# One transformer block: windowed attention, top-k sparse attention and routed experts

A Trainium2 kernel in Tile, and a series of changes to it. Each change is traced through the code, then its result is given.

The kernel streams projection weights through SBUF pages, splits them into high and low float32r parts, and runs a windowed attention branch (`swa_*`) and a top-k sparse branch (`dsa_*`) for 512 tokens. After a first layer norm and a router, each job in `work` gathers 64 tokens for each of its experts and runs `up_proj` and, but for the last job, `down_proj`; tokens beyond an expert's 64 go into further tiles, the first of all these as job "ov" and the rest in `tc.For_i` ahead of job 15. TensorE writes eight PSUM banks, two for each of "mm", "qk", "tr" and "pv", and ScalarE and VectorE empty them. SBUF work tiles share the slots of "pg", "ms", "lg" and "pt": a slot is taken at a tile's first write and comes back after its last access. The eight parts that add a job's result into `acc` wait in `late` and are issued between the matmuls of the next job.

## The inputs

The reference program's inputs, by name, type and shape:

~~~text
x: float32 [1, 512, 1024]
w_in: float32 [1, 1024, 4552]
kv_norm_g: float32 [1, 128]
w_uv: float32 [1, 8, 128, 64]
w_branch_a: float32 [1, 512, 1024]
sinks: float32 [1, 8]
w_branch_b: float32 [1, 512, 1024]
w_out: float32 [1, 1024, 1024]
rel_bias: float32 [32, 16]
ln1_g: float32 [1, 1024]
ln1_b: float32 [1, 1024]
w_group: float32 [1, 1024, 4]
b_group: float32 [1, 4]
w_router: float32 [1, 1024, 32]
b_router: float32 [1, 32]
w_gate: float32 [1, 32, 1024, 256]
w_up: float32 [1, 32, 1024, 256]
w_down: float32 [1, 32, 256, 1024]
ln2_g: float32 [1, 1024]
ln2_b: float32 [1, 1024]
~~~

## The kernel

This version passes the check below. Parts that the changes do not touch are left out, as marked.

~~~python
import functools
import math
from contextlib import ExitStack
import concourse.bass as bass
import concourse.tile as tile
from concourse import mybir
from concourse.masks import make_identity
from concourse._compat import with_exitstack
F32 = mybir.dt.float32
F32R = mybir.dt.float32r
BF16 = mybir.dt.bfloat16
I32 = mybir.dt.int32
AF = mybir.ActivationFunctionType
ALU = mybir.AluOpType
AX = mybir.AxisListType
PSUM = bass.MemoryType.PSUM
DRAM = bass.MemoryType.DRAM
P = 128
D = 1024
T = 512
NB = 4
KC = 8
NE = 32
CAP = 64
NEG = -float(2.0 ** 100)
GONE = -3.0e38
ALPHA = 2.0 ** 0.25
LN_EPS = 1e-5
RMS_EPS = 1e-6
PAGES = 20
WARM = 14
OV_AT = 8
LOOP_AT = 15
PRE = [3, 6]
WO_PRE = {9: 8, 15: 16}
ORDER = ["k", "i0", "i1", "i2", "i3", "t0", "t1", "t2", "t3", "K", "b0", "g0", "b1", "g1", "b2", "g2", "b3", "g3",
         "q0", "q1", "q2", "q3", "g4", "q4", "g5", "q5", "g6", "q6", "g7", "q7"] + [f"g{i}" for i in range(8, 16)]
TILES = [n for n in ORDER if n[0] != "t"]
SWA_AT = "g3"
DSA_FILL = (1, 1)
@with_exitstack
def block_kernel(ctx: ExitStack, tc: tile.TileContext, xT, x, w_tm, w_in, w_uv, w_br, w_out, relb, oh,
                 kv_g, sinks, ln1_g, ln1_b, ln1_t, w_rt, b_rt, w_up, w_dn, ln2_g, ln2_b, out):
    nc = tc.nc
    const = ctx.enter_context(tc.tile_pool(name="const", bufs=1))
    dram = ctx.enter_context(tc.tile_pool(name="dram", bufs=1, space=DRAM))
    psum = ctx.enter_context(tc.tile_pool(name="psum", bufs=1, space=PSUM))
    small = ctx.enter_context(tc.tile_pool(name="small", bufs=4))
    pages = ctx.enter_context(tc.tile_pool(name="pages", bufs=1))
    def bank(tag, bufs):
        return psum.tile([P, 512], F32, name=tag, tag=tag, bufs=bufs)
    def mm_bank():
        return bank("mm", 2)
    def qk_bank():
        return bank("qk", 2)
    def tr_bank():
        return bank("tr", 2)
    def pv_bank():
        return bank("pv", 2)
    def page(dt, name):
        return pages.tile([P, 2048], dt, name=name, tag="pg", bufs=PAGES)
    def temp(dt, name, tag="ms"):
        return pages.tile([P, 512], dt, name=name, tag=tag, bufs={"ms": 4, "lg": 6, "pt": 6}[tag])
    def bcast(src, n):
        return bass.AP(tensor=src.tensor, offset=src.offset, ap=[[0, P], [1, n]])
    def split(raw, hi, lo):
        nc.scalar.activation(hi, raw, AF.Copy)
        nc.vector.tensor_sub(lo, raw, hi.bitcast(F32))
    def mm3(o, a, b, start, stop):
        nc.tensor.matmul(o, a[0], b[0], start=start, stop=False)
        nc.tensor.matmul(o, a[0], b[1], start=False, stop=False)
        nc.tensor.matmul(o, a[1], b[0], start=False, stop=stop)
    raws, tiles = {}, {}
    at = {"load": 0, "split": 0}
    def w_load_upto(n):
        while at["load"] < min(n, len(TILES) // 2):
            i = at["load"]
            raws[i] = page(F32, "wraw")
            if i == 0:
                nc.sync.dma_start(raws[i][:, 0:1024], w_in[i][:, 0:1024])
            else:
                nc.sync.dma_start(raws[i], w_in[i])
            at["load"] += 1
    def w_split_upto(n):
        while at["split"] < min(n, len(TILES)):
            i = at["split"]
            w_load_upto(i // 2 + 1)
            hl = page(F32R, "whl")
            split(raws[i // 2][:, (i % 2) * 1024:(i % 2 + 1) * 1024], hl[:, 0:1024], hl[:, 1024:2048])
            v = hl.rearrange("p (s k c) -> p s k c", s=2, k=KC)
            tiles[i] = (v[:, 0], v[:, 1])
            at["split"] += 1
# ... lines 93 to 118 left out
    def fill(n):
        for _ in range(n):
            done.add(next(steps, None))
    def need(name):
        while name not in done:
            fill(1)
    iot = const.tile([P, T], F32, name="iot")
    nc.gpsimd.iota(iot, pattern=[[1, T]], base=1, channel_multiplier=0, allow_small_or_imprecise_dtypes=True)
    part1 = const.tile([P, 1], F32, name="part1")
    nc.gpsimd.iota(part1, pattern=[[0, 1]], base=1, channel_multiplier=1, allow_small_or_imprecise_dtypes=True)
    before = const.tile([P, P], BF16, name="before")
    nc.vector.tensor_scalar(before, iot[:, 0:P], part1, None, op0=ALU.is_gt)
    ones = const.tile([P, P], BF16, name="ones")
    nc.vector.memset(ones, 1.0)
    rank4 = const.tile([P, 4], F32, name="rank4")
    nc.vector.tensor_scalar(rank4, iot[:, 0:4], -1.0, 5.0, op0=ALU.mult, op1=ALU.add)
    info = const.tile([P, NB, 16, 5], BF16, name="info")
# ... lines 136 to 138 left out
    ident = const.tile([P, P], F32, name="ident")
    make_identity(nc, ident)
    identr = const.tile([P, P], F32R, name="identr")
    nc.vector.tensor_copy(identr, ident)
    tri = const.tile([P, P], F32, name="tri")
    nc.gpsimd.memset(tri, 0.0)
    nc.gpsimd.affine_select(out=tri, in_=tri, pattern=[[-1, P]], compare_op=ALU.is_ge, fill=NEG, base=0,
                            channel_multiplier=1)
    warm = temp(BF16, "warm")
    nc.vector.memset(warm, 0.0)
    relx = small.tile([33, 16], F32, name="relx", bufs=1)
# ... lines 150 to 152 left out
    dra = dram.tile([8, 640], F32, name="dra")
    drb = dram.tile([8, 384], F32, name="drb")
    ska = dram.tile([8, P, 256], F32, name="ska")
    skb = dram.tile([8, P, 512], F32, name="skb")
# ... lines 157 to 178 left out
    kvg = const.tile([P, P], F32, name="kvg")
    nc.sync.dma_start(kvg, bcast(kv_g, P))
    snk = const.tile([P, 8], F32, name="snk")
    nc.sync.dma_start(snk, bcast(sinks, 8))
    tmraw = page(F32, "tmraw")
    nc.sync.dma_start(tmraw, w_tm)
    pgV = page(F32, "pgV")
    ckv = pgV[:, 0:512].rearrange("p (b c) -> p b c", b=NB)
    vb = pgV[:, 512:1024].rearrange("p (b c) -> p b c", b=NB)
    widx = const.tile([P, NB, 8], F32, name="widx")
    def stack_heads(src_ps, n, scale, h, dst):
        for s in range(2):
            t = dst[(2 * h + s) // 4][:, ((2 * h + s) % 4) * T:((2 * h + s) % 4) * T + n]
            src = src_ps[s * 64:(s + 1) * 64, :n]
            nc.scalar.activation(t[0:64], src, AF.Copy, scale=scale)
            nc.vector.scalar_tensor_tensor(t[64:128], src, scale, t[0:64].bitcast(F32), op0=ALU.mult,
                                           op1=ALU.subtract)
    def stack_keys(src, t, s):
        a, b = (slice(z * 64, (z + 1) * 64) for z in (s, 1 - s))
        nc.scalar.activation(t[a, 0], src, AF.Copy)
        nc.vector.tensor_sub(t[a, 1], src, t[a, 0].bitcast(F32))
        nc.sync.dma_start(t[b].bitcast(F32), t[a].bitcast(F32))
    pgA = page(F32R, "pgA")
    pgB = page(F32R, "pgB")
    kidx = pgA[:, 0:1024].rearrange("p (s t) -> p s t", s=2)
    ckvT = pgB[:, 0:1024].rearrange("p (s t) -> p s t", s=2)
    ckh = pgB[:, 1024:1536].rearrange("p (b c) -> p b c", b=NB)
    ckl = pgB[:, 1536:2048].rearrange("p (b c) -> p b c", b=NB)
    msk = {3: pgA[:, 1024:1536], 2: pgA[:, 1536:1920], 1: const.tile([P, 256], F32R, name="msk1")}
    wT = temp(F32, "wT")
    tmh = page(F32R, "tmh")
    tml = page(F32R, "tml")
    tmhv = tmh.rearrange("p (k c) -> p k c", k=KC)
    tmlv = tml.rearrange("p (k c) -> p k c", k=KC)
    qs = [page(F32R, "qs") for _ in range(2)]
    raw_kv = temp(F32, "rawkv", "lg")
    ms4 = small.tile([P, NB], F32, name="ms4", bufs=1)
    def post_k(_, ps):
        stack_keys(ps[0:64], kidx, 0)
        nc.scalar.activation(wT[64:72], ps[64:72], AF.Copy, scale=8.0 ** -0.5)
    def post_t(b, ps):
        nc.scalar.activation(raw_kv[:, b * P:(b + 1) * P], ps[:, 0:128], AF.Copy)
        nc.scalar.activation(vb[:, b], ps[:, 128:256], AF.Copy)
        sq = small.tile([P, P], F32, name="sq", bufs=1)
        nc.scalar.activation(sq, raw_kv[:, b * P:(b + 1) * P], AF.Square, accum_out=ms4[:, b:b + 1])
    post["k"] = post_k
    post["i"] = lambda i, ps: stack_heads(ps, 384, 1.0, i, qs)
    post["t"] = post_t
    need("k")
    for a, n, h in ((0, 512, 0), (512, 128, 0), (640, 384, 8)):
        pr = qk_bank()
        nc.tensor.matmul(pr[0:8, 0:n], relx[:, h:h + 8], ohp[0:33, a:a + n], start=True, stop=True)
        nc.vector.tensor_copy(rows[0:8, a:a + n], pr[0:8, 0:n])
    nc.gpsimd.dma_start(dra, rows[0:8, 0:640])
    nc.gpsimd.dma_start(drb, rows[0:8, 640:1024])
    need("i0")
# ... lines 235 to 240 left out
    def index_score(b, h):
# ... lines 242 to 247 left out
        nc.tensor.matmul(ps[:, :n], lh, kidx[:, 1, :n], start=False, stop=True)
        rl = temp(F32, "rl")
        nc.scalar.activation(rl[:, :n], ps[:, :n], AF.Relu, scale=0.125)
        if h == 0:
# ... lines 252 to 265 left out
    def topk_steps():
        for b in range(1, NB):
            acc = score[b]
            for r in range(16):
                mx = small.tile([P, 8], F32, name="mx8")
                nc.vector.max(out=mx, in_=acc)
                yield 1
                nc.vector.match_replace(out=acc, in_to_replace=mx, in_values=acc, imm_value=GONE)
                yield 1
            nc.vector.tensor_scalar(msk[b], acc, -2.0e38, NEG, op0=ALU.is_gt, op1=ALU.mult)
            yield 1
    tk = topk_steps()
    def topk(n):
        for _ in range(n):
            next(tk, 0)
    def spread(n, row, cols, sk):
        per = 2048 // n
        t = [page(F32, "bias") for _ in range(8 // per)]
        nc.scalar.dma_start(sk, bass.AP(tensor=row.tensor, offset=row.offset + P - 1,
                                        ap=[[cols, 8], [-1, P], [1, n]]))
        for j, pg in enumerate(t):
            nc.scalar.dma_start(pg.rearrange("p (h n) -> p h n", h=per),
                                sk[j * per:(j + 1) * per].rearrange("h p n -> p h n"))
        return [t[h // per][:, (h % per) * n:(h % per + 1) * n] for h in range(8)]
    tgs = []
    def post_g(i, ps):
        if i % 4 == 0:
            tgs.append(page(F32, "tg"))
        c = (i % 4) * T
        nc.scalar.activation(tgs[i // 4][:, c:c + T], ps, AF.Tanh, scale=0.5)
    kbs = []
    def post_K(_, ps):
        pgK = page(F32R, "pgK")
        for g in range(2):
            t = pgK[:, g * 1024:(g + 1) * 1024].rearrange("p (s t) -> p s t", s=2)
            stack_keys(ps[g * 64:(g + 1) * 64], t, g)
            kbs.append(t)
    qb = []
    def post_b(i, ps):
        if i % 2 == 0:
            qb.append(page(F32R, "qb"))
        stack_heads(ps, T, 0.125, i, qb)
# ... lines 308 to 312 left out
    for b in range(NB):
        nc.vector.scalar_tensor_tensor(ckv[:, b], raw_kv[:, b * P:(b + 1) * P], ms4[:, b:b + 1], kvg, op0=ALU.mult,
                                       op1=ALU.mult)
        topk(2)
# ... lines 317 to 321 left out
    nc.vector.tensor_sub(ckvT[:, 1], tp, ckvT[:, 0].bitcast(F32))
    tb_bias = spread(256, drb, 384, ska)
    while SWA_AT not in done:
        fill(1)
        topk(1)
    ybh = page(F32R, "ybh").rearrange("p (i t) -> p i t", i=4)
    ybl = page(F32R, "ybl").rearrange("p (i t) -> p i t", i=4)
    def swa_logits(b):
        n = P if b == 0 else 2 * P
        per = 512 // n
        m8 = small.tile([P, 8], F32, name="m8")
        Ls = []
        for c in range(8 // per):
            psq = qk_bank()
            L = temp(F32, "Lb", "lg")
            for ii in range(per):
                h = c * per + ii
                o = psq[:, ii * n:(ii + 1) * n]
                lh = qb[h // 4][:, (h % 4) * T + b * P:(h % 4) * T + (b + 1) * P]
                ks = slice((b + 1) * P - n, (b + 1) * P)
                nc.tensor.matmul(o, lh, kbs[h // 4][:, 0, ks], start=True, stop=False)
                nc.tensor.matmul(o, lh, kbs[h // 4][:, 1, ks], start=False, stop=True)
            for ii in range(per):
                h = c * per + ii
                Ls.append(L[:, ii * n:(ii + 1) * n])
                nc.vector.tensor_tensor_reduce(Ls[h], psq[:, ii * n:(ii + 1) * n], tb_bias[h][:, 256 - n:], 1.0,
                                               snk[:, h:h + 1], ALU.add, ALU.max, m8[:, h:h + 1])
            fill(1)
            topk(1)
        return Ls, m8
    def swa_probs(b, Ls, m8):
        s8 = small.tile([P, 8], F32, name="s8a")
        nm = small.tile([P, 8], F32, name="nm")
        nc.vector.tensor_scalar(nm, m8, -1.0, None, op0=ALU.mult)
        se = small.tile([P, 8], F32, name="se")
        nc.vector.tensor_add(se, nm, snk)
        for h in range(8):
            nc.scalar.activation(Ls[h], Ls[h], AF.Exp, bias=nm[:, h:h + 1], accum_out=s8[:, h:h + 1])
        nc.scalar.activation(se, se, AF.Exp)
        nc.vector.tensor_add(s8, s8, se)
        nc.vector.reciprocal(s8, s8)
        for h in range(8):
            nc.scalar.activation(Ls[h], Ls[h], AF.Copy, scale=s8[:, h:h + 1])
    def swa_out(b, Ls):
        n = P if b == 0 else 2 * P
        py = pv_bank()
        parts = [(s, g) for s in range(n // P) for g in range(2)]
        pts = {}
        def turn(s, g):
            tp = tr_bank()
            for i in range(4):
                nc.tensor.transpose(tp[:, i * P:(i + 1) * P], Ls[g * 4 + i][:, s * P:(s + 1) * P], ident)
            pt = temp(F32, "ptb", "pt")
            if g == 0:
                nc.scalar.activation(pt, tp, AF.Copy)
            else:
                nc.vector.tensor_copy(pt, tp)
            pts[s, g] = pt
        turn(*parts[0])
        for x in range(len(parts)):
            if x + 1 < len(parts):
                turn(*parts[x + 1])
            fill(1)
# ... lines 385 to 393 left out
    def post_q(h, o):
        if h % 2 == 0:
            ql[h // 2] = page(F32R, "ql").rearrange("p (h s t) -> p h s t", h=2, s=2)
        t = ql[h // 2][:, h % 2]
        nc.scalar.activation(t[:, 0], o, AF.Copy, scale=sc)
        nc.vector.scalar_tensor_tensor(t[:, 1], o, sc, t[:, 0].bitcast(F32), op0=ALU.mult, op1=ALU.subtract)
    post["q"] = post_q
    lg = {0: swa_logits(0)}
    swa_probs(0, *lg[0])
    for b in range(NB):
        if b + 1 < NB:
            lg[b + 1] = swa_logits(b + 1)
            swa_probs(b + 1, *lg[b + 1])
        fill(1)
        topk(2)
        swa_out(b, lg.pop(b)[0])
    topk(200)
    ta_bias = spread(512, dra, 640, skb)
    yah = page(F32R, "yah").rearrange("p (i t) -> p i t", i=4)
    yal = page(F32R, "yal").rearrange("p (i t) -> p i t", i=4)
    split(ckv, ckh, ckl)
    def dsa_logits(h):
        t = ql[h // 2][:, h % 2]
        La, Lb_, Lc = (temp(F32, "La", "lg") for _ in range(3))
        Ls = {0: La[:, 0:128], 1: La[:, 128:384], 2: Lb_[:, 0:384], 3: Lc}
        m4 = small.tile([P, 4], F32, name="ma4")
        for b in range(NB):
            n = (b + 1) * P
            c0 = P if b == 1 else 0
            if b != 1:
                psq = qk_bank()
            o = psq[:, c0:c0 + n]
            tq = slice(b * P, (b + 1) * P)
            nc.tensor.matmul(o, t[:, 0, tq], ckvT[:, 0, :n], start=True, stop=False)
            nc.tensor.matmul(o, t[:, 0, tq], ckvT[:, 1, :n], start=False, stop=False)
            if b:
                nc.tensor.matmul(o, identr, msk[b], start=False, stop=False)
            nc.tensor.matmul(o, t[:, 1, tq], ckvT[:, 0, :n], start=False, stop=True)
            nc.vector.tensor_tensor_reduce(Ls[b], o, ta_bias[h][:, T - n:], 1.0, -3.0e38, ALU.add, ALU.max,
                                           m4[:, b:b + 1])
            if b:
                fill(DSA_FILL[0])
        s4 = small.tile([P, 4], F32, name="sa4")
        nm = small.tile([P, 4], F32, name="nma")
        nc.vector.tensor_scalar(nm, m4, -1.0, None, op0=ALU.mult)
        for b in range(NB):
            nc.scalar.activation(Ls[b], Ls[b], AF.Exp, bias=nm[:, b:b + 1], accum_out=s4[:, b:b + 1])
        nc.vector.reciprocal(s4, s4)
        for b in range(NB):
            if b < 2:
                nc.vector.tensor_scalar(Ls[b], Ls[b], s4[:, b:b + 1], None, op0=ALU.mult)
            else:
                nc.scalar.activation(Ls[b], Ls[b], AF.Copy, scale=s4[:, b:b + 1])
        return Ls
    wuv = pgV[:, 1024:1536].rearrange("p (h d) -> p h d", h=8)
    nc.scalar.dma_start(wuv, w_uv.rearrange("p (h d) -> p h d", h=8))
    oTs = {}
    def dsa_out(h, Ls):
        po = pv_bank()
        grps = ((0,), (1,), (2, 3))
        pts = {}
        def turn(g):
            tp = tr_bank()
            w = 0
            for s in g:
                for b in range(s, NB):
                    nc.tensor.transpose(tp[:, w:w + P], Ls[b][:, s * P:(s + 1) * P], ident)
                    w += P
            ph, pl = temp(F32R, "ptah", "pt"), temp(F32R, "ptal", "pt")
            nc.scalar.activation(ph[:, :w], tp[:, :w], AF.Copy)
            nc.vector.tensor_sub(pl[:, :w], tp[:, :w], ph[:, :w].bitcast(F32))
            pts[g] = (ph, pl)
        turn(grps[0])
        for x in range(3):
# ... lines 468 to 472 left out
            for s in grps[x]:
                n = (NB - s) * P
                mm3(po[:, s * P:], (ckh[:, s], ckl[:, s]), (ph[:, c:c + n], pl[:, c:c + n]), s == 0, s == 3)
                c += n
        oT = temp(F32, "oT")
        nc.scalar.activation(oT, po, AF.Copy)
        oTs[h] = oT
    def dsa_up(i):
        pu = pv_bank()
        for s in range(2):
            nc.tensor.matmul(pu[s * 64:(s + 1) * 64], wuv[:, 2 * i + s], oTs[2 * i + s], start=True, stop=True)
        nc.scalar.activation(yah[:, i], pu, AF.Copy)
        nc.vector.tensor_sub(yal[:, i], pu, yah[:, i].bitcast(F32))
    need("q0")
    lg = {0: dsa_logits(0)}
    for h in range(8):
        if h + 1 < 8:
            need(f"q{h + 1}")
            lg[h + 1] = dsa_logits(h + 1)
        if h and h % 2 == 0:
            dsa_up(h // 2 - 1)
        dsa_out(h, lg.pop(h))
    fill(2)
    dsa_up(3)
# ... lines 497 to 500 left out
    def br_prep(j):
        if j < 8:
            if j % 2 == 0:
                braws[j // 2] = page(F32, "braw")
                nc.sync.dma_start(braws[j // 2], w_br[j // 2])
            bhl = page(F32R, "bhl")
            split(braws[j // 2][:, (j % 2) * 1024:(j % 2 + 1) * 1024], bhl[:, 0:1024], bhl[:, 1024:2048])
            bhls[j] = bhl.rearrange("p (z s k c) -> p z s k c", z=2, s=2, k=4)
    woraw = {}
    def wo_load(i):
        woraw[i] = page(F32, "woraw")
        nc.sync.dma_start(woraw[i], w_out[i])
    def wo_prep(i):
        hi, lo = page(F32R, "woh"), page(F32R, "wol")
        raw = woraw.pop(i)
        for z in range(2):
            c = slice(z * 1024, (z + 1) * 1024)
            split(raw[:, c], hi[:, c], lo[:, c])
        for k in range(KC):
            wo[i, k] = (hi[:, k * 256:(k + 1) * 256], lo[:, k * 256:(k + 1) * 256])
# ... lines 521 to 525 left out
    def load_pieces(n):
        for e, q in pieces[loaded["n"]:n]:
            t = page(F32, "wexp")
            if q < 2:
                nc.sync.dma_start(t, w_up[e, q])
                ups.setdefault(e, []).append(t)
            else:
                nc.sync.dma_start(t, w_dn[e])
                dns[e] = t
        loaded["n"] = max(n, loaded["n"])
    sel = const.tile([P, NB, NE], BF16, name="sel")
    wts = const.tile([P, NB, NE], F32, name="wts")
    key = const.tile([P, NB, NE], F32, name="key")
    lgt = const.tile([P, NB, 36], F32, name="lgt")
    lgm = const.tile([P, NB, NE], F32, name="lgm")
    tops = const.tile([P, 2, NB], F32, name="tops")
    wrt = const.tile([P, KC, 36], F32, name="wrt")
    nc.sync.dma_start(wrt, w_rt.rearrange("p (k c) -> p k c", k=KC))
    ln1c = const.tile([P, 2, KC], F32, name="ln1c")
    nc.sync.dma_start(ln1c, ln1_t.rearrange("p (z k) -> p z k", z=2))
    cst = const.tile([P, 2, 36], F32, name="cst")
    def route_consts():
        brt = temp(F32, "brt")[:, 0:36]
        nc.sync.dma_start(brt, bcast(b_rt, 36))
        bw = temp(F32, "bw")[:, 0:KC * 36].rearrange("p (k c) -> p k c", k=KC)
# ... lines 551 to 601 left out
    def stats(z, st, q):
        nc.vector.bn_stats(st[:, q], z[:, q * T:(q + 1) * T])
    def deviation(st, eps):
        mv = small.tile([P, 2], F32, name="mv")
        nc.vector.bn_aggr(mv, st)
        rs = small.tile([P, 1], F32, name="rs")
        nc.vector.tensor_scalar(rs, mv[:, 1:2], eps, None, op0=ALU.add)
        nc.scalar.activation(rs, rs, AF.Sqrt)
        nc.vector.reciprocal(rs, rs)
        return mv, rs
    def normalise(z, mv, rs):
        sh = small.tile([P, 1], F32, name="sh")
        nc.vector.scalar_tensor_tensor(sh, mv[:, 0:1], -1.0, rs, op0=ALU.mult, op1=ALU.mult)
        nc.scalar.activation(z, z, AF.Identity, scale=rs, bias=sh)
    def scale_shift(z, mv, rs, g, shared=False):
        for q in range(2):
            c = slice(q * T, (q + 1) * T)
            e = nc.gpsimd if shared and q else nc.vector
            if shared:
                e.tensor_mul(z[:, c], z[:, c], g[:, c])
                e.tensor_add(z[:, c], z[:, c], g[:, D + q * T:D + (q + 1) * T])
            else:
                e.scalar_tensor_tensor(z[:, c], z[:, c], mv[:, 0:1], g[:, c], op0=ALU.subtract, op1=ALU.mult)
                e.scalar_tensor_tensor(z[:, c], z[:, c], rs, g[:, D + q * T:D + (q + 1) * T], op0=ALU.mult,
                                       op1=ALU.add)
    plg = qk_bank()[:, 0:NB * 36].rearrange("p (b c) -> p b c", b=NB)
    xts = {}
    def router_turn(b, q):
        tp = tr_bank()
        for k in range(2):
            c = (q * 2 + k) * P
            nc.tensor.transpose(tp[:, k * P:(k + 1) * P], acc[b][:, c:c + P], ident)
        xt = temp(F32, "x1T")
        nc.scalar.activation(xt[:, 0:256], tp[:, 0:256], AF.Copy)
        xts[b, q] = xt
    def router_part(b, q):
        xt = xts.pop((b, q))
        for k in range(2):
            nc.tensor.matmul(plg[:, b], xt[:, k * P:(k + 1) * P], wrt[:, q * 2 + k],
                             start=(b == 0 and q == 0 and k == 0), stop=(q == 3 and k == 1), skip_group_check=True)
    def route(b, mv, rs):
        r = small.tile([P, 4], F32, name="rr", bufs=2)
# ... lines 644 to 649 left out
        gv = small.tile([P, 4], F32, name="gv", bufs=2)
# ... lines 651 to 656 left out
        mx = small.tile([P, 16], F32, name="mx16", bufs=2)
# ... lines 658 to 660 left out
        s32 = small.tile([P, NE], F32, name="s32", bufs=2)
# ... lines 662 to 664 left out
    def queue(b):
        pp = qk_bank()
        for bb in range(b):
            nc.tensor.matmul(pp[:, 0:NE], ones, sel[:, bb], start=(bb == 0), stop=False)
        nc.tensor.matmul(pp[:, 0:NE], before, sel[:, b], start=(b == 0), stop=True)
        nc.vector.scalar_tensor_tensor(key[:, b], pp[:, 0:NE], 1.0, sel[:, b], op0=ALU.add, op1=ALU.mult)
    def route_weights():
        eg = small.tile([P, NB, 4], F32, name="eg", bufs=1)
# ... lines 673 to 676 left out
        r = small.tile([P, 2, NB], F32, name="wr", bufs=1)
# ... lines 678 to 683 left out
        wp = small.tile([P, NB, 16], F32, name="wp", bufs=1)
# ... lines 685 to 689 left out
    tok = const.tile([P, 16], F32, name="tok")
    wsl = const.tile([P, 16], F32, name="wsl")
    idx = const.tile([P, 16], I32, name="idx")
    def slots(i0, i1):
        pi = qk_bank()
        for i in range(i0, i1):
            G = temp(BF16, "G")[:, 0:T].rearrange("p (b s) -> p b s", b=NB)
# ... lines 697 to 702 left out
        v = small.tile([P, 16, 8], F32, name="sl", bufs=1)
# ... lines 704 to 710 left out
    x1d = dram.tile([T, D], F32, name="x1d")
    first = {0: [pv_bank(), pv_bank()]}
    def places_of(i, b):
        G = temp(F32, "G1")[:, 0:P]
        kv = key[:, b].rearrange("p (s e) -> p s e", s=2)[:, :, i:i + 1]
        nc.vector.tensor_tensor(G.rearrange("p (s c) -> p s c", s=2), iot[:, None, 0:CAP].to_broadcast([P, 2, CAP]),
                                kv.to_broadcast([P, 2, CAP]), ALU.is_equal)
        return G
    def first_gather(i, b):
        G = places_of(i, b)
        for k in range(KC):
            nc.tensor.matmul(first[i][k // 4][:, (k % 4) * P:(k % 4 + 1) * P], acc[b][:, k * P:(k + 1) * P], G,
                             start=(b == 0 and k % 4 == 0), stop=(b == NB - 1 and k % 4 == 3), skip_group_check=True)
    sts = [small.tile([P, 2, 6], F32, name="st") for _ in range(NB)]
    def normed(b):
        mv, rs = deviation(sts[b], LN_EPS)
        route(b, mv, rs)
        normalise(acc[b], mv, rs)
        scale_shift(acc[b], mv, rs, g1, True)
        nc.gpsimd.dma_start(x1d[b * P:(b + 1) * P], acc[b])
    units = [(q, b) for q in range(2) for b in range(NB)] + [(q, b) for b in range(NB) for q in (2, 3)]
    due = {}
    def later(n, f, *args):
        due.setdefault(n, []).append((f, args))
    for n in range(len(units) + 6):
        if n < len(units):
            q, b = units[n]
            if n in (4, 6):
# ... lines 739 to 757 left out
        for f, args in due.pop(n, ()):
            f(*args)
        if n == len(units) + 2:
            first[1] = [mm_bank(), mm_bank()]
            for b in range(3):
                first_gather(1, b)
    first_gather(1, 3)
    def gather(ix, m=P):
        pg = page(F32, "xg")
        nc.gpsimd.memset(pg[:, 0:D], 0.0)
        nc.gpsimd.indirect_dma_start(out=pg[0:m, 0:D], out_offset=None, in_=x1d[:, :],
                                     in_offset=bass.IndirectOffsetOnAxis(ap=ix, axis=0),
                                     bounds_check=T - 1, oob_is_err=False)
        return pg
    def evac_x(banks, o):
        r = []
        for q in range(2):
            c = o[:, q * T:(q + 1) * T]
            nc.scalar.activation(c, banks[q], AF.Copy)
            r += [c[:, k * P:(k + 1) * P] for k in range(4)]
        return r
    def transposed(pg):
        banks = []
        for q in range(2):
            tp = tr_bank()
            for k in range(4):
                c = (q * 4 + k) * P
                nc.tensor.transpose(tp[:, k * P:(k + 1) * P], pg[:, c:c + P], ident)
            banks.append(tp)
        return evac_x(banks, pg[:, D:2 * D])
    def run(parts, n):
        for _ in range(n):
            if parts:
                parts.pop(0)()
    def up_proj(xt, up, ph=None, parts=()):
        n = len(up)
        m = n * CAP
        ph = ph or mm_bank()
        for k in range(KC):
            for s in range(n):
                nc.tensor.matmul(ph[s * 64:(s + 1) * 64], xt[k][:, s * 64:(s + 1) * 64],
                                 up[s][k // 4][:, (k % 4) * T:(k % 4 + 1) * T], start=(k == 0), stop=(k == KC - 1))
            if k >= 2:
                run(parts, 1)
        h = temp(F32, "h")
        nc.scalar.activation(h[:m, 0:256], ph[:m, 0:256], AF.Silu)
        nc.vector.tensor_mul(h[:m, 0:256], h[:m, 0:256], ph[:m, 256:512])
        return h
    def turn_hidden(h, n, parts=()):
        m = n * CAP
        tp = tr_bank()
        for f in range(2):
            nc.tensor.transpose(tp[:, f * m:(f + 1) * m], h[:m, f * P:(f + 1) * P], ident[:m, :m])
        hT = temp(F32, "hT")
        nc.scalar.activation(hT[:, 0:2 * m], tp[:, 0:2 * m], AF.Copy)
        run(parts, KC)
        return hT
    def down_half(hT, dn, hf):
        m = len(dn) * CAP
        py = pv_bank()
        for f in range(2):
            for s in range(len(dn)):
                c = f * m + s * 64
                nc.tensor.matmul(py[s * 64:(s + 1) * 64], hT[:, c:c + 64],
                                 dn[s][:, f * D + hf * T:f * D + (hf + 1) * T], start=(f == 0), stop=(f == 1))
        return py[:m]
    def down_proj(h, dn, w_, parts=()):
        m = len(dn) * CAP
        hT = turn_hidden(h, len(dn), parts)
        r = []
        for hf in range(2):
            py = down_half(hT, dn, hf)
            yh_, yl_ = temp(F32R, "yh", ("lg", "pt")[hf]), temp(F32R, "yl", ("lg", "pt")[hf])
            nc.scalar.activation(yh_[:m], py, AF.Copy, scale=w_)
            nc.vector.scalar_tensor_tensor(yl_[:m], py, w_, yh_[:m].bitcast(F32), op0=ALU.mult, op1=ALU.subtract)
            r.append((yh_[:m], yl_[:m]))
        return r
    def places(tk_, m):
        ct = temp(F32R, "ct", "pt")
        nc.vector.tensor_scalar(ct[:m], iot[:m], tk_, None, op0=ALU.is_equal)
        return ct[:m]
    def combine(ct, y):
        def part(hf, b):
            pc = qk_bank()
            for z in range(2):
                nc.tensor.matmul(pc, ct[:, b * P:(b + 1) * P], y[hf][z], start=(z == 0), stop=(z == 1))
            a = acc[b][:, hf * T:(hf + 1) * T]
            nc.vector.tensor_add(a, a, pc)
        return [functools.partial(part, hf, b) for hf in range(2) for b in range(NB)]
    cnt = const.tile([P, NE], F32, name="cnt")
    ovt = const.tile([P, NE], F32, name="ovt")
    ovi = const.tile([P, NE], F32, name="ovi")
    ovk = const.tile([P, 4, NB], F32, name="ovk")
    novi = const.tile([P, 1], I32, name="novi")
    jc = const.tile([P, 1], F32, name="jc")
    tv = const.tile([P, NB, 2], F32, name="tv")
# ... lines 854 to 857 left out
    def overflow_tiles():
        pn = mm_bank()
        for b in range(NB):
            nc.tensor.matmul(pn[:, 0:NE], ones, sel[:, b], start=(b == 0), stop=(b == NB - 1))
        nc.vector.tensor_copy(cnt, pn[:, 0:NE])
        nc.vector.tensor_scalar(ovt, cnt, float(CAP), None, op0=ALU.is_gt)
        for m in range(2, T // CAP):
            nc.vector.scalar_tensor_tensor(ovt, cnt, float(m * CAP), ovt, op0=ALU.is_gt, op1=ALU.add)
        with nc.allow_low_precision("small whole numbers"):
            nc.vector.tensor_reduce(novi, ovt, axis=AX.X, op=ALU.add)
        o = small.tile([P, NE], F32, name="ov", bufs=1)
        nc.vector.memset(o, 1.0)
        nc.vector.tensor_tensor_scan(ovi, o, ovt, 0.0, op0=ALU.mult, op1=ALU.add)
        nc.vector.tensor_sub(o, ovi, ovt)
        nc.vector.tensor_scalar(o, o, float(CAP), -float(CAP), op0=ALU.mult, op1=ALU.add)
        g = small.tile([P, NB, NE], F32, name="ovg", bufs=1)
        nc.vector.tensor_tensor(g, key, o[:, None, :].to_broadcast([P, NB, NE]), ALU.add)
        nc.vector.scalar_tensor_tensor(g, key, float(CAP), g, op0=ALU.is_gt, op1=ALU.mult)
        nc.vector.tensor_reduce(ovk[:, 0], g, axis=AX.X, op=ALU.max)
        nc.vector.tensor_reduce(ovk[:, 1], g, axis=AX.X, op=ALU.add)
        nc.vector.tensor_sub(ovk[:, 1], ovk[:, 1], ovk[:, 0])
        w2 = small.tile([P, NB, NE], F32, name="ovw", bufs=1)
        for z in range(2):
            nc.vector.tensor_tensor(w2, g, ovk[:, z, :, None].to_broadcast([P, NB, NE]), ALU.is_equal)
            nc.vector.tensor_mul(w2, w2, wts)
            nc.vector.tensor_reduce(ovk[:, 2 + z], w2, axis=AX.X, op=ALU.add)
    def overflow_tile(j):
        o = small.tile([P, NE], F32, name="ov", bufs=1)
        nc.vector.tensor_scalar(o, ovi, j, None, op0=ALU.is_le)
        ef = small.tile([P, 1], F32, name="ef", bufs=1)
        nc.vector.tensor_reduce(ef, o, axis=AX.X, op=ALU.add)
        ei = small.tile([P, 1], I32, name="ei", bufs=1)
        nc.vector.tensor_scalar(ei, ef, float(NE - 1), None, op0=ALU.min)
        er = nc.values_load(ei[0:1, 0:1], engines=[mybir.EngineType.SP], min_val=0, max_val=NE - 1)
        jt = small.tile([P, 1], F32, name="jt", bufs=1)
        if isinstance(j, float):
            nc.vector.memset(jt, j * CAP)
        else:
            nc.vector.tensor_scalar(jt, j, float(CAP), None, op0=ALU.mult)
        kk = small.tile([P, 2, NB], F32, name="ovkk", bufs=1)
        nc.vector.tensor_scalar(kk, ovk[:, 0:2], jt, None, op0=ALU.subtract)
        og, ow = (temp(F32, "og").rearrange("p (z b c) -> p z b c", z=2, b=NB) for _ in range(2))
        nc.vector.tensor_tensor(og, iot[:, None, None, 0:CAP].to_broadcast([P, 2, NB, CAP]),
                                kk[:, :, :, None].to_broadcast([P, 2, NB, CAP]), ALU.is_equal)
        nc.vector.tensor_tensor(ow, og, ovk[:, 2:4, :, None].to_broadcast([P, 2, NB, CAP]), ALU.mult)
        so = small.tile([P, 3], F32, name="ovs", bufs=1)
        for c, m_ in enumerate((og, ow)):
            po = mm_bank()
            for b in range(NB):
                for z in range(2):
                    nc.tensor.matmul(po[0:CAP, 0:2], m_[:, z, b], tv[:, b], start=(b == 0 and z == 0),
                                     stop=(b == NB - 1 and z == 1))
            nc.vector.tensor_copy(so[0:CAP, c:c + 1], po[0:CAP, c:c + 1])
        nc.vector.tensor_scalar(so[0:CAP, 2:3], so[0:CAP, 0:1], 0.0, 4096.0, op0=ALU.is_equal, op1=ALU.mult)
        io = small.tile([P, 1], I32, name="ovi_", bufs=1)
        nc.vector.scalar_tensor_tensor(io[0:CAP], so[0:CAP, 0:1], -1.0, so[0:CAP, 2:3], op0=ALU.add, op1=ALU.add)
        pg = gather(io[0:CAP, 0:1], CAP)
        up = [page(F32, "wup") for _ in range(2)]
        dn = page(F32, "wdn")
        for q in range(2):
            nc.sync.dma_start(up[q], w_up[bass.ds(er, 1), q].rearrange("o p n -> (o p) n"))
        nc.sync.dma_start(dn, w_dn[bass.ds(er, 1)].rearrange("o p n -> (o p) n"))
        return pg, [up], [dn], so[0:CAP, 0:1], so[0:CAP, 1:2]
    xg0 = page(F32, "xg0")
    xt = {i: evac_x(first[i], xg0[:, i * D:(i + 1) * D]) for i in range(2)}
# ... lines 923 to 927 left out
    def stage(w):
        if w == "ov":
            jobs[w] = overflow_tile(0.0)
        else:
            pg = None
            load_pieces(6 * w + 6)
            if w >= 2:
                pg = gather(idx[:, w:w + 1])
            es = (w, w + 16)
            jobs[w] = (pg, [ups[e] for e in es], [dns[e] for e in es], tok[:, w:w + 1], wsl[:, w:w + 1])
# ... lines 938 to 940 left out
    stage(work[2])
    late = []
    for n, w in enumerate(work):
        if n % 2 == 0 and 4 + n < 16:
            slots(4 + n, 6 + n)
        if n == 2:
            overflow_tiles()
        if n + 3 < len(work):
            stage(work[n + 3])
        if n + 3 == len(work):
            g2 = page(F32, "ln2")
            nc.sync.dma_start(g2[:, 0:D], bcast(ln2_g, D))
            nc.sync.dma_start(g2[:, D:2 * D], bcast(ln2_b, D))
        if w == LOOP_AT:
            nov = nc.values_load(novi[0:1, 0:1], min_val=0, max_val=15)
            with tc.For_i(1, nov, 1):
                pg, up, dn, tk_, w_ = overflow_tile(jc)
                y = down_proj(up_proj(transposed(pg), up), dn, w_)
                run(combine(places(tk_, CAP), y), 8)
                nc.vector.tensor_scalar(jc, jc, 1.0, None, op0=ALU.add)
        pg, up, dn, tk_, w_ = jobs.pop(w)
        h = up_proj(xt.pop(w), up, None if n else pv_bank(), late)
        if n + 1 < len(work):
            ct = places(tk_, len(up) * CAP)
            if work[n + 1] not in xt:
                xt[work[n + 1]] = transposed(jobs[work[n + 1]][0])
            late = combine(ct, down_proj(h, dn, w_, late))
    run(late, 8)
    zs = page(F32, "zs")
    pz = [qk_bank() for _ in range(2)]
    for b in range(NB):
        G = places_of(15, b)
        for hf in range(2):
            nc.tensor.matmul(pz[hf], G, acc[b][:, hf * T:(hf + 1) * T], start=(b == 0), stop=(b == NB - 1))
    for hf in range(2):
        nc.scalar.activation(zs[:, hf * T:(hf + 1) * T], pz[hf], AF.Copy)
    ins = small.tile([P, 2, NB, 2], F32, name="ins", bufs=1)
    k15 = key.rearrange("p b (s e) -> p b s e", s=2)[:, :, :, 15]
    nc.vector.tensor_scalar(ins[:, 0], k15, float(CAP), None, op0=ALU.is_le)
    nc.vector.scalar_tensor_tensor(ins[:, 0], k15, 0.0, ins[:, 0], op0=ALU.is_gt, op1=ALU.mult)
    nc.vector.tensor_reduce(ins[:, 1, :, 0], ins[:, 0], axis=AX.X, op=ALU.add)
    nc.vector.tensor_scalar(ins[:, 1, :, 1], tv[:, :, 0], -1.0, None, op0=ALU.add)
    idl = small.tile([P, NB], I32, name="idl", bufs=1)
    nc.vector.scalar_tensor_tensor(idl, ins[:, 1, :, 0], 4096.0, ins[:, 1, :, 1], op0=ALU.mult, op1=ALU.add)
    def store(rows, ix):
        nc.gpsimd.indirect_dma_start(out=out[:, :], out_offset=bass.IndirectOffsetOnAxis(ap=ix, axis=0), in_=rows,
                                     in_offset=None, bounds_check=T - 1, oob_is_err=False)
    def finish(z, ix, shared):
        st = small.tile([P, 2, 6], F32, name="st")
        for q in range(2):
            stats(z, st, q)
        mv, rs = deviation(st, LN_EPS / ALPHA ** 2)
        if shared:
            normalise(z, mv, rs)
        scale_shift(z, mv, rs, g2, shared)
        store(z, ix)
    hT = turn_hidden(h, 2)
    for hf in range(2):
        z = zs[:, hf * T:(hf + 1) * T]
        nc.vector.scalar_tensor_tensor(z, down_half(hT, dn, hf), w_, z, op0=ALU.mult, op1=ALU.add)
    for b in range(NB):
        finish(acc[b], idl[:, b:b + 1], True)
    finish(zs[:, 0:D], idx[:, 15:16], False)
def _buckets(dist):
    import numpy as np
    n = np.maximum(dist, 0)
    nf = np.maximum(n, 1).astype(np.float32)
    large = 16 + (np.log(nf / np.float32(16)) / np.float32(math.log(8.0)) * np.float32(16)).astype(np.int32)
    return np.where(n < 16, n, np.minimum(large, 31))
def _layout(i):
    import numpy as np
# ... lines 1012 to 1017 left out
    def cols(a, n):
        return w[:, a:a + n]
    r["w_tm"] = c(np.concatenate([cols(1024, P), cols(2376, P)], 1).reshape(KC, P, 256)
                  .transpose(1, 0, 2)).reshape(P, KC * 256)
    at = {"i": 1152, "b": 1736, "q": 0, "K": 2248}
    def tile_cols(n):
        if n == "k":
            return np.concatenate([cols(1664, 64)] + [cols(1728, 8)] * 8, 1)
        j = int(n[1:] or 0)
        return cols(2504 + j % 2 * D + j // 2 * P, P) if n[0] == "g" else cols(at[n[0]] + j * P, P)
    tl = [tile_cols(n) for n in TILES]
    tl = np.stack(tl).reshape(17, 2, KC, P, P)
# ... lines 1030 to 1052 left out
    r["b_rt"] = c(np.concatenate([i["b_group"][0], i["b_router"][0]]))
    up = np.stack([i["w_gate"][0], i["w_up"][0]], 2).reshape(NE, 2, 4, P, 512)
    r["w_up"] = c(up.transpose(0, 1, 3, 2, 4)).reshape(NE, 2, P, 2048)
    r["w_dn"] = c(i["w_down"][0].reshape(NE, 2, P, D).transpose(0, 2, 1, 3)).reshape(NE, P, 2048)
    return r
_INS = ["xT", "x", "w_tm", "w_in", "w_uv", "w_br", "w_out", "relb", "oh", "kv_g", "sinks", "ln1_g", "ln1_b", "ln1_t",
        "w_rt", "b_rt", "w_up", "w_dn", "ln2_g", "ln2_b"]
def kernel(**inputs):
# ... lines 1061 to 1067 left out
    for name in _INS:
        a = laid[name]
        arrays[f"in_{name}_dram"] = a
        args.append(nc.dram_tensor(f"in_{name}_dram", a.shape, mybir.dt.from_np(a.dtype), kind="ExternalInput").ap())
    args.append(nc.dram_tensor("out_0_dram", (T, D), F32, kind="ExternalOutput").ap())
    with _tile.TileContext(nc) as tc:
        block_kernel(tc, *args)
    r = _run(nc, [arrays], core_ids=[0])
    return r.results[0]["out_0_dram"].reshape(1, T, D)
~~~

## The check

Each version is built for the chip and then run in the instruction-level simulator with its race detector on. The run must end, and the outputs must be finite and agree with the reference within bounds. A version can fail by a data race (a PSUM bank conflict among them), a semaphore race, a deadlock, NaN or inf, wrong values, a read of memory that it has not written, or a refusal by the build. The simulator fills memory that was never written with NaN and refuses most reads of bytes that still belong to an earlier tile. Tile gives a tile its slot at its first write; tiles of one tag take their slots in the order in which the code first writes them, while other ready work may be reordered; a deadlock over slots is found when the kernel is built.

## Change 1, to the kernel above

This one passes the check and is taken as given; some later changes start from it.

~~~diff
--- before.py
+++ after.py
@@ -219,7 +219,7 @@
     def post_t(b, ps):
         nc.scalar.activation(raw_kv[:, b * P:(b + 1) * P], ps[:, 0:128], AF.Copy)
         nc.scalar.activation(vb[:, b], ps[:, 128:256], AF.Copy)
-        sq = small.tile([P, P], F32, name="sq", bufs=1)
+        sq = temp(F32, "sq")[:, 0:P]
         nc.scalar.activation(sq, raw_kv[:, b * P:(b + 1) * P], AF.Square, accum_out=ms4[:, b:b + 1])
     post["k"] = post_k
     post["i"] = lambda i, ps: stack_heads(ps, 384, 1.0, i, qs)
@@ -331,9 +331,10 @@
         per = 512 // n
         m8 = small.tile([P, 8], F32, name="m8")
         Ls = []
+        pgL = page(F32, "Lb")
         for c in range(8 // per):
             psq = qk_bank()
-            L = temp(F32, "Lb", "lg")
+            L = pgL[:, c * 512:(c + 1) * 512]
             for ii in range(per):
                 h = c * per + ii
                 o = psq[:, ii * n:(ii + 1) * n]
@@ -414,8 +415,8 @@
     split(ckv, ckh, ckl)
     def dsa_logits(h):
         t = ql[h // 2][:, h % 2]
-        La, Lb_, Lc = (temp(F32, "La", "lg") for _ in range(3))
-        Ls = {0: La[:, 0:128], 1: La[:, 128:384], 2: Lb_[:, 0:384], 3: Lc}
+        pgL = page(F32, "La")
+        Ls = {0: pgL[:, 0:128], 1: pgL[:, 128:384], 2: pgL[:, 512:896], 3: pgL[:, 1024:1536]}
         m4 = small.tile([P, 4], F32, name="ma4")
         for b in range(NB):
             n = (b + 1) * P
~~~

## Change 2, to the kernel above

~~~diff
--- before.py
+++ after.py
@@ -60,7 +60,7 @@
     def page(dt, name):
         return pages.tile([P, 2048], dt, name=name, tag="pg", bufs=PAGES)
     def temp(dt, name, tag="ms"):
-        return pages.tile([P, 512], dt, name=name, tag=tag, bufs={"ms": 4, "lg": 6, "pt": 6}[tag])
+        return pages.tile([P, 512], dt, name=name, tag=tag, bufs=4)
     def bcast(src, n):
         return bass.AP(tensor=src.tensor, offset=src.offset, ap=[[0, P], [1, n]])
     def split(raw, hi, lo):
~~~

The change gives each of the tags "ms", "lg" and "pt" four slots, where "lg" and "pt" had six. Two things are to be checked: whether the "lg" tiles of `dsa_logits(h + 1)` can get slots while `dsa_out(h)` has still to read its own, and whether the "pt" tiles written inside `tc.For_i` can get slots while the `ct` and results held by `late` are unread.

`dsa_logits` takes three "lg" tiles, `La`, `Lb_` and `Lc`, and head h + 1 is called before `dsa_out(h)`, so six are asked of four slots. First writes keep code order, so head h owns three slots before head h + 1 gets one. The transposes in `turn` that read head h need its tiles, `ident` and a "tr" bank, and nothing of head h + 1. They are ready work that may go ahead of the blocked write, and they give three slots back. No circle forms.

`down_proj` takes its second pair from "pt", so a pending `late` holds `ct`, one `yh_` and one `yl_`: three of four slots. The body of `tc.For_i` writes the same three kinds, all read together by `combine`. That is 3 + 3 = 6 against 4.

The pending parts are issued behind the loop. Their `pc` tiles follow the body's eight in tag "qk" and their adds follow the body's on `acc[b]`, so they cannot go first. The loop waits for `late`, `late` waits for the loop, and the build deadlocks.

Verdict: it deadlocks.

Result: the version deadlocked.

~~~text
DeadlockException: Deadlock detected!
Tile yh_5862 (needed by I-5752, BassTileLoopBlock from kernel.py::956) is waiting for a slot of tag 'pt' of pool 'pages' (bufs=4); only 3 of that tag's slots are held (by ct_5693, yh_5734, yl_5735), but this control-flow block can't start until as many are free as its body uses.
If the tiles on a line above must be live at the same time, raise bufs= for their tag or give some of them another tag.
  line 1073, in kernel: with _tile.TileContext(nc) as tc:
~~~

## Change 3, on top of change 1

~~~diff
--- before.py
+++ after.py
@@ -60,7 +60,7 @@
     def page(dt, name):
         return pages.tile([P, 2048], dt, name=name, tag="pg", bufs=PAGES)
     def temp(dt, name, tag="ms"):
-        return pages.tile([P, 512], dt, name=name, tag=tag, bufs={"ms": 4, "lg": 6, "pt": 6}[tag])
+        return pages.tile([P, 512], dt, name=name, tag=tag, bufs=4)
     def bcast(src, n):
         return bass.AP(tensor=src.tensor, offset=src.offset, ap=[[0, P], [1, n]])
     def split(raw, hi, lo):
@@ -211,7 +211,7 @@
     tmhv = tmh.rearrange("p (k c) -> p k c", k=KC)
     tmlv = tml.rearrange("p (k c) -> p k c", k=KC)
     qs = [page(F32R, "qs") for _ in range(2)]
-    raw_kv = temp(F32, "rawkv", "lg")
+    raw_kv = pgV[:, 1536:2048]
     ms4 = small.tile([P, NB], F32, name="ms4", bufs=1)
     def post_k(_, ps):
         stack_keys(ps[0:64], kidx, 0)
@@ -219,7 +219,7 @@
     def post_t(b, ps):
         nc.scalar.activation(raw_kv[:, b * P:(b + 1) * P], ps[:, 0:128], AF.Copy)
         nc.scalar.activation(vb[:, b], ps[:, 128:256], AF.Copy)
-        sq = temp(F32, "sq")[:, 0:P]
+        sq = small.tile([P, P], F32, name="sq", bufs=1)
         nc.scalar.activation(sq, raw_kv[:, b * P:(b + 1) * P], AF.Square, accum_out=ms4[:, b:b + 1])
     post["k"] = post_k
     post["i"] = lambda i, ps: stack_heads(ps, 384, 1.0, i, qs)
@@ -828,13 +828,13 @@
         r = []
         for hf in range(2):
             py = down_half(hT, dn, hf)
-            yh_, yl_ = temp(F32R, "yh", ("lg", "pt")[hf]), temp(F32R, "yl", ("lg", "pt")[hf])
+            yh_, yl_ = temp(F32R, "yh", "pt"), temp(F32R, "yl", "pt")
             nc.scalar.activation(yh_[:m], py, AF.Copy, scale=w_)
             nc.vector.scalar_tensor_tensor(yl_[:m], py, w_, yh_[:m].bitcast(F32), op0=ALU.mult, op1=ALU.subtract)
             r.append((yh_[:m], yl_[:m]))
         return r
     def places(tk_, m):
-        ct = temp(F32R, "ct", "pt")
+        ct = temp(F32R, "ct")
         nc.vector.tensor_scalar(ct[:m], iot[:m], tk_, None, op0=ALU.is_equal)
         return ct[:m]
     def combine(ct, y):
@@ -953,6 +953,7 @@
             nc.sync.dma_start(g2[:, 0:D], bcast(ln2_g, D))
             nc.sync.dma_start(g2[:, D:2 * D], bcast(ln2_b, D))
         if w == LOOP_AT:
+            run(late, 8)
             nov = nc.values_load(novi[0:1, 0:1], min_val=0, max_val=15)
             with tc.For_i(1, nov, 1):
                 pg, up, dn, tk_, w_ = overflow_tile(jc)
@@ -962,10 +963,10 @@
         pg, up, dn, tk_, w_ = jobs.pop(w)
         h = up_proj(xt.pop(w), up, None if n else pv_bank(), late)
         if n + 1 < len(work):
-            ct = places(tk_, len(up) * CAP)
             if work[n + 1] not in xt:
                 xt[work[n + 1]] = transposed(jobs[work[n + 1]][0])
-            late = combine(ct, down_proj(h, dn, w_, late))
+            y = down_proj(h, dn, w_, late)
+            late = combine(places(tk_, len(up) * CAP), y)
     run(late, 8)
     zs = page(F32, "zs")
     pz = [qk_bank() for _ in range(2)]
~~~

The change gives every `temp` tag four slots, moves `raw_kv` into `pgV`, `sq` to `small`, `yh_`/`yl_` to "pt" and `ct` to "ms", builds `ct` after `down_proj`, and runs `late` before the loop. Two things are to be checked: whether every `late` part is issued before the next "pt" results are written, and whether "ms" can hold `ct` beside `h`, `hT`, `og` and `ow`.

`combine` returns 2 × 4 = 8 parts. The next `up_proj` issues one for each k from 2 to 7, and `run(parts, KC)` in `turn_hidden` issues the other two. `down_half` and the first new `yh_` come after that, so four "pt" results have all their readers ahead of the next four. In front of the loop `run(late, 8)` issues all eight, and the body's four results find four slots.

In "ms" a job writes `h`, `hT` and, after `down_proj`, `ct`. The old `ct` stands beside the new `h` and `hT`, three of four. `slots` also writes two `G` tiles at even `n`, and staging "ov" writes `og` and `ow`; these tiles are read inside those functions, so their slots come back without waiting for `late`. At the loop no outside tile holds "ms": `ct` was read by `run(late, 8)`, `h` by the transposes, `hT` by `down_half`. In the body `og` and `ow` are read by the `po` matmuls before `h` is written, so five tiles pass through four slots.

`raw_kv` takes columns 1536:2048 of `pgV`, beyond `ckv` (0:512), `vb` (512:1024) and `wuv` (1024:1536). A `turn` in `dsa_out` writes two "pt" tiles, so two groups fit four slots.

Verdict: it passes the check.

Result: the version passed the check.

## Change 4, on top of change 3

~~~diff
--- before.py
+++ after.py
@@ -953,7 +953,6 @@
             nc.sync.dma_start(g2[:, 0:D], bcast(ln2_g, D))
             nc.sync.dma_start(g2[:, D:2 * D], bcast(ln2_b, D))
         if w == LOOP_AT:
-            run(late, 8)
             nov = nc.values_load(novi[0:1, 0:1], min_val=0, max_val=15)
             with tc.For_i(1, nov, 1):
                 pg, up, dn, tk_, w_ = overflow_tile(jc)
@@ -963,10 +962,10 @@
         pg, up, dn, tk_, w_ = jobs.pop(w)
         h = up_proj(xt.pop(w), up, None if n else pv_bank(), late)
         if n + 1 < len(work):
+            ct = places(tk_, len(up) * CAP)
             if work[n + 1] not in xt:
                 xt[work[n + 1]] = transposed(jobs[work[n + 1]][0])
-            y = down_proj(h, dn, w_, late)
-            late = combine(places(tk_, len(up) * CAP), y)
+            late = combine(ct, down_proj(h, dn, w_, late))
     run(late, 8)
     zs = page(F32, "zs")
     pz = [qk_bank() for _ in range(2)]
~~~

The change removes `run(late, 8)` before the overflow loop and again builds `ct` ahead of `transposed` and `down_proj`. Two things are to be checked: whether the four "ms" slots can serve the new `ct` while the previous `ct` and `h` are still needed, and whether `down_proj` inside `tc.For_i` can get "pt" slots while the parts in `late` have still to read theirs.

A job now writes `h`, `ct` and `hT` to "ms" in that order, while the previous `ct` waits for its last two parts, which `turn_hidden` issues after `hT`. That is 1 + 3 = 4 tiles in four slots, and `h` is read by the transposes ahead of `hT`. Ordinary jobs are served.

At `if w == LOOP_AT:` none of the eight parts in `late` has been issued, so its `ct` holds one "ms" slot and three are free. The loop is scheduled as one unit and starts once the slots its body uses are free. The body writes `og`, `ow`, `h`, `hT` and `ct`, five tiles of a four-slot tag, and uses all four. The parts stand behind the loop: their `pc` banks follow the body's eight in "qk", and their adds follow the body's on `acc[b]`. Each side waits for the other.

"pt" holds a second fault: the results in `late` keep four of four slots and the body writes four more. `overflow_tile` writes `og` before `down_proj` writes `yh_`, so "ms" is met first.

Verdict: it deadlocks.

Result: the version deadlocked.

~~~text
DeadlockException: Deadlock detected!
Tile og_5757 (needed by I-5725, BassTileLoopBlock from kernel.py::957) is waiting for a slot of tag 'ms' of pool 'pages' (bufs=4); only 1 of that tag's slots is held (by ct_5666), but this control-flow block can't start until as many are free as its body uses.
If the tiles on a line above must be live at the same time, raise bufs= for their tag or give some of them another tag.
  line 1074, in kernel: with _tile.TileContext(nc) as tc:
~~~

## Change 5, on top of change 1

~~~diff
--- before.py
+++ after.py
@@ -60,7 +60,7 @@
     def page(dt, name):
         return pages.tile([P, 2048], dt, name=name, tag="pg", bufs=PAGES)
     def temp(dt, name, tag="ms"):
-        return pages.tile([P, 512], dt, name=name, tag=tag, bufs={"ms": 4, "lg": 6, "pt": 6}[tag])
+        return pages.tile([P, 512], dt, name=name, tag=tag, bufs=4)
     def bcast(src, n):
         return bass.AP(tensor=src.tensor, offset=src.offset, ap=[[0, P], [1, n]])
     def split(raw, hi, lo):
@@ -211,7 +211,7 @@
     tmhv = tmh.rearrange("p (k c) -> p k c", k=KC)
     tmlv = tml.rearrange("p (k c) -> p k c", k=KC)
     qs = [page(F32R, "qs") for _ in range(2)]
-    raw_kv = temp(F32, "rawkv", "lg")
+    raw_kv = pgV[:, 1536:2048]
     ms4 = small.tile([P, NB], F32, name="ms4", bufs=1)
     def post_k(_, ps):
         stack_keys(ps[0:64], kidx, 0)
@@ -828,7 +828,7 @@
         r = []
         for hf in range(2):
             py = down_half(hT, dn, hf)
-            yh_, yl_ = temp(F32R, "yh", ("lg", "pt")[hf]), temp(F32R, "yl", ("lg", "pt")[hf])
+            yh_, yl_ = temp(F32R, "yh", "pt"), temp(F32R, "yl", "pt")
             nc.scalar.activation(yh_[:m], py, AF.Copy, scale=w_)
             nc.vector.scalar_tensor_tensor(yl_[:m], py, w_, yh_[:m].bitcast(F32), op0=ALU.mult, op1=ALU.subtract)
             r.append((yh_[:m], yl_[:m]))
~~~

The change gives every `temp` tag four slots, moves `raw_kv` into `pgV[:, 1536:2048]`, and takes all `yh_` and `yl_` tiles from "pt", where `ct` also stays. Two things are to be checked: whether `raw_kv` shares no columns of `pgV` with `ckv`, `vb` or `wuv`, and whether four "pt" slots suffice for `ct` and the results, with `late` pending across `tc.For_i`.

`raw_kv` covers columns 1536:2048 of `pgV`. `ckv` has 0:512, `vb` 512:1024 and `wuv` 1024:1536, so the four share no column.

A job writes `ct`, both results for `hf` 0 and `yh_` for `hf` 1, which fills the four "pt" slots; `yl_` for `hf` 1 is a fifth. Behind an ordinary job the four parts with `hf` 0 read, of these "pt" tiles, only `ct` and the first pair. They are ready work that may go ahead of that `yl_`, and they give two slots back.

The job in front of `tc.For_i` lacks this way out. Its parts come behind the loop in the code: their `pc` banks follow the body's eight in tag "qk", and their adds follow the body's on `acc[b]`. The body's own five "pt" tiles come after that `yl_` in first-write order. So `yl_` waits for a slot of `ct`, `yh_`, `yl_` or `yh_`, these wait for the parts, the parts wait for the loop, and the loop waits behind `yl_`. The build deadlocks.

Verdict: it deadlocks.

Result: the version deadlocked.

~~~text
DeadlockException: Deadlock detected!
Tile yl_5708 (needed by I-5710, InstTensorScalarPtr from kernel.py::833) is waiting for a slot of tag 'pt' of pool 'pages' (bufs=4); all of that tag's slots are held by ct_5666, yh_5698, yh_5707, yl_5699.
If the tiles on a line above must be live at the same time, raise bufs= for their tag or give some of them another tag.
  line 1074, in kernel: with _tile.TileContext(nc) as tc:
~~~

## Change 6, on top of change 3

~~~diff
--- before.py
+++ after.py
@@ -60,7 +60,7 @@
     def page(dt, name):
         return pages.tile([P, 2048], dt, name=name, tag="pg", bufs=PAGES)
     def temp(dt, name, tag="ms"):
-        return pages.tile([P, 512], dt, name=name, tag=tag, bufs=4)
+        return pages.tile([P, 512], dt, name=name, tag=tag, bufs={"ms": 4, "pt": 5}[tag])
     def bcast(src, n):
         return bass.AP(tensor=src.tensor, offset=src.offset, ap=[[0, P], [1, n]])
     def split(raw, hi, lo):
@@ -219,7 +219,7 @@
     def post_t(b, ps):
         nc.scalar.activation(raw_kv[:, b * P:(b + 1) * P], ps[:, 0:128], AF.Copy)
         nc.scalar.activation(vb[:, b], ps[:, 128:256], AF.Copy)
-        sq = small.tile([P, P], F32, name="sq", bufs=1)
+        sq = temp(F32, "sq")[:, 0:P]
         nc.scalar.activation(sq, raw_kv[:, b * P:(b + 1) * P], AF.Square, accum_out=ms4[:, b:b + 1])
     post["k"] = post_k
     post["i"] = lambda i, ps: stack_heads(ps, 384, 1.0, i, qs)
@@ -834,7 +834,7 @@
             r.append((yh_[:m], yl_[:m]))
         return r
     def places(tk_, m):
-        ct = temp(F32R, "ct")
+        ct = temp(F32R, "ct", "pt")
         nc.vector.tensor_scalar(ct[:m], iot[:m], tk_, None, op0=ALU.is_equal)
         return ct[:m]
     def combine(ct, y):
@@ -871,13 +871,12 @@
         nc.vector.tensor_tensor_scan(ovi, o, ovt, 0.0, op0=ALU.mult, op1=ALU.add)
         nc.vector.tensor_sub(o, ovi, ovt)
         nc.vector.tensor_scalar(o, o, float(CAP), -float(CAP), op0=ALU.mult, op1=ALU.add)
-        g = small.tile([P, NB, NE], F32, name="ovg", bufs=1)
+        g, w2 = (temp(F32, "ovg")[:, 0:NB * NE].rearrange("p (b e) -> p b e", b=NB) for _ in range(2))
         nc.vector.tensor_tensor(g, key, o[:, None, :].to_broadcast([P, NB, NE]), ALU.add)
         nc.vector.scalar_tensor_tensor(g, key, float(CAP), g, op0=ALU.is_gt, op1=ALU.mult)
         nc.vector.tensor_reduce(ovk[:, 0], g, axis=AX.X, op=ALU.max)
         nc.vector.tensor_reduce(ovk[:, 1], g, axis=AX.X, op=ALU.add)
         nc.vector.tensor_sub(ovk[:, 1], ovk[:, 1], ovk[:, 0])
-        w2 = small.tile([P, NB, NE], F32, name="ovw", bufs=1)
         for z in range(2):
             nc.vector.tensor_tensor(w2, g, ovk[:, z, :, None].to_broadcast([P, NB, NE]), ALU.is_equal)
             nc.vector.tensor_mul(w2, w2, wts)
~~~

The change gives "pt" five slots, returns `ct` to it, and moves `sq` and the `g` and `w2` tiles of `overflow_tiles` from `small` to "ms". Two things are to be checked: whether five "pt" slots hold a job's four results and `ct` until its `late` parts have run, and whether the four "ms" slots can serve `g` and `w2` beside the other "ms" tiles then live.

`down_proj` writes four results and `places` then writes `ct`, five "pt" tiles for five slots. `combine` gives eight parts: the next `up_proj` issues six, for k from 2 to 7, and `turn_hidden` issues two before `down_half`. Every reader of the old five therefore precedes the first new `yh_`. In front of the loop `run(late, 8)` issues all eight, so the body's four results and `ct` find five slots.

`g` and `w2` are written in `overflow_tiles` at `n == 2`, each using 4 × 32 = 128 of 512 columns. Their readers stand in the same function, end with the `z` = 1 pass, and use `key`, `wts` and `ovk` but no later "ms" tile. The two `G` tiles that `slots` writes just ahead are read inside `slots`, and the preceding job's `h` and `hT` are read by transposes and by `down_half`, all issued earlier. So both slots come back without waiting for anything behind them.

In the loop `og`, `ow`, `h` and `hT` are four tiles for four "ms" slots, and `late` holds none. `sq` is written by one activation and only `ms4` is used, so its slot returns after that instruction.

Verdict: it passes the check.

Result: the version passed the check.
